# A change to a kernel

A Trainium2 kernel in raw Bass. Each change is traced through the code before it is run; then its result is given, and at the end why.

## The inputs

From the reference program:

~~~python
D_MODEL = 1024
BATCH = 1
SEQ = 256
DEPTH = 2
RMS_EPS = 1e-5
SSD_EXPAND = 2
SSD_INNER = SSD_EXPAND * D_MODEL
SSD_HEAD_DIM = 64
SSD_HEADS = SSD_INNER // SSD_HEAD_DIM
SSD_STATE = 128
SSD_GROUPS = 4
SSD_HPG = SSD_HEADS // SSD_GROUPS
SSD_CONV = 4
SSD_CHUNK = 128
SSD_CONV_CH = SSD_INNER + 2 * SSD_GROUPS * SSD_STATE
ATTN_HEAD_DIM = 128
ATTN_KV_HEADS = D_MODEL // ATTN_HEAD_DIM
ATTN_PATTERNS = ((128, 1), (512, 4), (2048, 16))
ATTN_N_PAT = len(ATTN_PATTERNS)
ATTN_Q_HEADS = ATTN_N_PAT * ATTN_KV_HEADS
ATTN_OUT = ATTN_KV_HEADS * ATTN_HEAD_DIM
ATTN_BLOCK = 128
ROPE_THETA = 500000.0
ROPE_DIM = ATTN_HEAD_DIM // 4
FFN_HIDDEN = -(-8 * D_MODEL // (3 * 256)) * 256
_SEGMENTS = (SSD_INNER, SSD_CONV_CH, SSD_HEADS, ATTN_Q_HEADS * ATTN_HEAD_DIM,
             ATTN_OUT, ATTN_OUT, D_MODEL, D_MODEL)
IN_SPLITS = tuple(int(s) for s in np.cumsum(_SEGMENTS)[:-1])
N_IN = int(sum(_SEGMENTS))
PLE_DIM = 256
MIX_WIDTH = D_MODEL
RET_HEAD_DIM = 128
def setup_inputs(seed=0):
    out = dict(first_inputs(seed))
    for name, value in second_inputs(seed + 1).items():
        if name != "x":
            out[name + "_2"] = value
    return out
def setup_inputs(seed=0):
    import zlib
    import numpy as np
    out = dict(_drawn_inputs(seed))
    spreads = {}
    factors = {'d_skip': 4.931,
     'ssd_norm': 2.779,
     'ret_norm_g_2': 5.82,
     'q_norm_g_2': 8.0,
     'k_norm_g_2': 8.0,
     'ple_norm_g_2': 4.488,
     'rel_bias_2': 6.977}
    for name, (base, spread) in spreads.items():
        noise = np.random.default_rng([zlib.crc32(name.encode()), seed]).standard_normal(out[name].shape)
        drawn = base * np.exp(spread * noise) if base else spread * noise
        out[name] = __import__('jax').numpy.asarray(drawn.astype(out[name].dtype))
    for name, factor in factors.items():
        out[name] = (out[name] * factor).astype(out[name].dtype)
    return out
~~~

## The kernel

This version passes the check below. Parts that the changes do not touch are left out, as marked.

~~~python
from contextlib import ExitStack
import numpy as np
import concourse.bass as bass
from concourse import mybir
F32 = mybir.dt.float32
F32R = mybir.dt.float32r
U16 = mybir.dt.uint16
ALU = mybir.AluOpType
ACT = mybir.ActivationFunctionType
AX = mybir.AxisListType
P = 128
D = 1024
KD = D // P
S = 256
T = S // P
L = 2
INNER, GROUPS, STATE = 2048, 4, 128
HEADS = 32
HPG = HEADS // GROUPS
HD = INNER // HEADS
TAPS = 4
FFN = 2816
KF = FFN // P
EPS1, EPS2 = 1e-5, 1e-6
NEG = -1e30
SCALE = float(P) ** -0.5
PATTERNS = ((128, 1), (512, 4), (2048, 16))
NPAT = len(PATTERNS)
BUCKETS, MAX_DIST = 32, 2048
REV = S + P
RING = 3
CH = 2048
W_COLS = 512
# ... lines 34 to 37 left out
DT_AT = 5120
NT1 = len(TILES1)
SSD_AT = 2 * NT1
ATT_AT = SSD_AT + INNER // 256
OUT_AT = ATT_AT + D // 256
GU_AT = OUT_AT + D // 256
NGU = FFN // 256
DOWN_AT = GU_AT + 2 * NGU
SINGLES = 4
DOWN_FULL = (KF - SINGLES) // 2
# ... lines 48 to 50 left out
FULL_AT = DOWN_AT + SINGLES
PAIRED1 = (OUT_AT - 1, GU_AT - 1, CHUNKS1 - 1)
QUARTERS = ((0, 0), (1, 0), (0, 1), (1, 1))
ACT_TILE = [sum(name[0] not in "xBC" for name in TILES1[:i + 1]) for i in range(NT1)]
VEC_TILE = [sum(name[0] in "xBC" for name in TILES1[:i + 1]) for i in range(NT1)]
# ... lines 56 to 58 left out
PLE_AT = 12
OUT2_AT = 2 * NT2 + 1
GATE_AT = OUT2_AT + D // 256
# ... lines 62 to 64 left out
C_MIX, C_FFN, C_CW, C_CB, C_SN = 0, 8, 16, 112, 136
C_DTB, C_AL, C_DS, C_WDT = 152, 184, 216, 248
N_PAR1 = C_WDT + KD * HEADS
C_NG, C_YW, C_QN, C_KN, C_FG, C_PT = 0, 8, 16, 17, 18, 26
N_PAR2 = C_PT + 2 * S
N_PAR = max(N_PAR1, N_PAR2)
K_ID, K_GAIN, K_TRI, K_LATER, K_STEPS, K_MASK = 0, 136, 144, 272, 400, 528
K_ROPE1 = K_MASK + NPAT * S
K_KDEC = K_ROPE1 + 2 * T * 32
K_HEAD = K_KDEC + 4
N_CONST1 = K_HEAD + HEADS
K_ROPE2 = 0
K_DECAY = K_ROPE2 + 2 * T * P
K_QPOW = K_DECAY + 4 * P
N_CONST2 = K_QPOW + 4 * P
VCH1, SCH1 = 70, 4
def tile_chunk(i):
    return 2 * i + (2 * i >= PLE_AT)
class Chain:
    def __init__(self, sem):
        self.sem, self.base, self.n = sem, 0, 0
    def start(self, base):
        self.base, self.n = base, 0
    def then(self, eng, ins):
        ins.then_inc(self.sem, 1)
        self.n += 1
        eng.wait_ge(self.sem, self.base + self.n)
class Signal:
    def __init__(self, sem, per):
        self.sem, self.per = sem, per
    def at(self, layer, n):
        return layer * self.per + n
def bc(ap, *shape):
    return ap.to_broadcast([P, *shape])
def build(nc, stream, pars, const1, const2, onehot, relb, final_g, ple_g, w_x, out, rev):
    ctx = ExitStack()
    with ctx:
        def sb(name, shape, dt=F32):
            return ctx.enter_context(nc.sbuf_tensor(name, shape, dt))
        def sem(name):
            return ctx.enter_context(nc.semaphore(name))
        W = sb("w_raw", [P, RING, CH])
        WH = sb("w_high", [P, RING, CH], F32R)
        WL = sb("w_low", [P, RING, CH], F32R)
# ... lines 109 to 125 left out
        X = sb("scratch", [P, 16384])
        ps = ctx.enter_context(nc.psum_tensor("ps", [P, 8, 512], F32))
# ... lines 128 to 136 left out
        at = [0]
        def cut(n, start=None):
            if start is None:
                start, at[0] = at[0], at[0] + n
            return X[:, start:start + n]
        def early(name, part, tile, n, dt=F32):
            at_byte = b_at + (part * 24 + tile) * S * 4
            return nc.alloc_sbuf_tensor_at(name, [P, n], dt, offset=at_byte)
# ... lines 145 to 148 left out
        EM = [early(f"ssd_decay{i}", 1, 16 + 4 * i, HPG * P)[:, :].rearrange("p (e l) -> p e l", e=HPG)
              for i in range(2)]
        DR = [early(f"decay_rows{t}", 1, 8 + 4 * t, HPG * P, F32R) for t in range(T)]
        def words(name, at_col, shape):
            return nc.alloc_sbuf_tensor_at(name, [P, *shape], U16, offset=x_at + at_col * 4)
        BC0 = cut(2048)
        BC = BC0.rearrange("p (j s) -> p j s", j=8)
        gate_s = BC0.rearrange("p (t n) -> p t n", t=T)
        Y0 = cut(2048)
        Y = [Y0[:, i * 1024:(i + 1) * 1024].rearrange("p (t n) -> p t n", t=T) for i in range(2)]
        gate_a = Y0.rearrange("p (t n) -> p t n", t=T)
        BTOK_AT = at[0]
# ... lines 161 to 164 left out
        Q_AT = at[0]
# ... lines 166 to 169 left out
        ac_words = [Q0[:, 1024 + i * 512:1536 + i * 512].bitcast(U16).rearrange("p (n h) -> p n h", h=2) for i in range(2)]
        act_half = [words(f"act_halves{i}", i * 512, [1024]) for i in range(2)]
        act_turn = [words(f"act_turned_halves{i}", 1024 + i * 512, [8, P]) for i in range(2)]
        actT = Q0[:, 2048:3072].rearrange("p (i n) -> p i n", i=2)
        actT_words = [Q0[:, 2048 + i * 512:2560 + i * 512].bitcast(U16).rearrange("p (n h) -> p n h", h=2) for i in range(2)]
        E_AT = at[0]
# ... lines 176 to 203 left out
        at[0] = 0
# ... lines 205 to 220 left out
        MV_AT = at[0]
# ... lines 222 to 225 left out
        ST_AT = at[0]
        sT = cut(1024).rearrange("p (t h n) -> p t h n", t=T, h=4)
        V2 = cut(2048)
        ev2 = [V2[:, i * 1024:(i + 1) * 1024].rearrange("p (t n) -> p t n", t=T) for i in range(2)]
# ... lines 230 to 233 left out
        ret_half = [words(f"ret_halves{n}", (ST_AT, MV_AT)[n], [2 * T * 512])[:, :] for n in range(2)]
# ... lines 235 to 247 left out
        def tiny(n):
            sat[0] += n
            return small[:, sat[0] - n:sat[0]]
# ... lines 251 to 285 left out
        def signal(name, per):
            return Signal(sem(name), per)
# ... lines 288 to 290 left out
        step_ps = signal("step_ps", 5)
        bc_ps = signal("bc_ps", 2)
        xt_ps = signal("xt_ps", GROUPS)
        row_ps = signal("row_ps", 2 * GROUPS)
        state_ps = signal("state_ps", GROUPS)
        yd_ps = signal("yd_ps", 2 * GROUPS)
        off_ps = signal("off_ps", GROUPS)
        yt_ps = signal("yt_ps", 2 * GROUPS)
        qk_ps = signal("qk_ps", 1)
        qk_split = signal("qk_split", 7)
        qk_turned = [signal("qk_turned0", 16 * 4), signal("qk_turned1", 16 * 3)]
        score_ps = signal("score_ps", 8)
        pt_ps = signal("pt_ps", 8)
        o_ps = signal("o_ps", 8)
        act_split = signal("act_split", NGU)
        act_turned = signal("act_turned", 16 * NGU)
        t0_done = signal("t0_done", 1)
        att_done = signal("att_done", 3)
        out_done = signal("out_done", 3)
        down_done = signal("down_done", 3)
        tile_out = signal("tile_out", ACT_TILE[-1])
        start_high = signal("start_high", 4)
        merged_high = signal("merged_high", 4)
        ffn_high = signal("ffn_high", 4)
        start_squared = signal("start_squared", 1)
        ffn_squared = signal("ffn_squared", 1)
        start_root = signal("start_root", 1)
        ffn_root = signal("ffn_root", 1)
        rinv_out = signal("rinv_out", 1)
        conv_first = signal("conv_first", 6)
        conv_act = signal("conv_act", 6)
# ... lines 322 to 336 left out
        act_whole = signal("act_whole", NGU)
# ... lines 338 to 369 left out
        act_rows = signal("act_rows", NGU)
# ... lines 371 to 375 left out
        ret_split = signal("ret_split", 2)
# ... lines 377 to 401 left out
        rotated = signal("rotated", 2)
# ... lines 403 to 428 left out
        XT = (2, 5, 8, 11)
        ZT = (6, 9, 12, 14)
        QK = (("k0", 3, 1, 15), ("q0", 7, 1, 21), ("q2", 10, 1, 27), ("q4", 13, 1, 33),
              ("k1", 17, 1, 44), ("q1", 19, 0, 46), ("q3", 20, 2, 46), ("q5", 21, 1, 47))
        QK_SPLIT = (12, 20, 26, 32, 42, 44, 46)
        QK_MERGE = (14, 24, 30, 34, 46, 47, 48)
        QK_LAST = 47
        CONV_AT = 4
        HEAD_AT = (36, 38, 40, 42, 48, 50, 52, 54)
        assert [TILES1.index(q[0]) for q in QK] == [q[1] for q in QK]
        assert all(TILES1[i] == f"x{g}" for g, i in enumerate(XT)) and all(TILES1[i] == f"z{g}" for g, i in enumerate(ZT))
        RET_SPLIT, RET_MERGE = (6, 8), (9, 11)
        def tok(t):
            return slice(t * P, (t + 1) * P)
        def four(ap):
            return ap.rearrange("p (j n) -> p j n", j=4)
        def words_of(ap):
            return ap.rearrange("p t n -> p (t n)").bitcast(U16).rearrange("p (n h) -> p n h", h=2)
        def half_of(i):
            return slice(i * 512, (i + 1) * 512)
        def part_of(w, c, i):
            return w[:, c, i * CH // 2:(i + 1) * CH // 2]
        @block.sync
        def _(sp):
            def load_h(q):
                t, i = QUARTERS[q]
                sp.dma_start(h[:, t, half_of(i)], w_x[t * P:(t + 1) * P, half_of(i)]).then_inc(h_loaded[q], 16)
            def load_rows(l, g, t):
                if g == 0:
                    sp.wait_ge(rows_masked.sem, rows_masked.at(l, 1))
                    sp.wait_ge(cumt_out.sem, cumt_out.at(l, 1))
                else:
                    sp.wait_ge(row_ps.sem, row_ps.at(l, 2 * (g - 1) + t + 1))
                n = t * 2 * HEADS + g * 2 * HPG
                sp.dma_start(DR[t][0:2, :].bitcast(F32), cumT[n:n + 2 * HPG, :].bitcast(F32)).then_inc(rows_loaded[t].sem, 16)
            def turn_qk(l, c):
                for n, at_c in enumerate(QK_SPLIT):
                    if c == at_c + 3:
                        sp.wait_ge(qk_split.sem, qk_split.at(l, n + 1))
                        sp.dma_start_transpose(qk_turn[n].rearrange("p (m r) -> p m r", r=P), qk_half[n])\
                            .then_inc(qk_turned[n % 2].sem, 16)
            def load(idx, slot, block, off, n):
                sp.wait_ge(split_done, idx + 1)
                sp.dma_start(W[:, slot, 0:n], stream[bass.ds(block * P, P), off:off + n]).then_inc(w_loaded[slot], 16)
            def load_half(c, i, loaded):
                sp.dma_start(part_of(W, c, i), stream[c * P:(c + 1) * P, i * CH // 2:(i + 1) * CH // 2]).then_inc(loaded, 16)
            load_h(0)
            load_h(1)
# ... lines 477 to 481 left out
            load_half(1, 1, w_loaded[1])
            sp.dma_start(par[:, :], pars[0:P, :]).then_inc(par_loaded, 16)
            for l in range(L):
                for c in range(1, 70):
# ... lines 486 to 488 left out
                    if l == 0 and c == 2:
                        sp.dma_start(con[:, K_TRI:N_CONST1], const1[:, K_TRI:N_CONST1]).then_inc(masks_loaded, 16)
                    for g, i in enumerate(XT):
                        for t in range(T):
                            if c == (13 if g == 0 else 2 * i + 6 + 2 * t):
                                load_rows(l, g, t)
                sp.wait_ge(ffn_weighted.sem, ffn_weighted.at(l, 4))
                sp.dma_start(par[:, :], pars[bass.ds((l + 1) * P, P), :]).then_inc(par_loaded, 16)
                for c in range(70, CHUNKS1 + 1):
                    k = c - DOWN_AT
                    if c < DOWN_AT:
                        load(l * CHUNKS1 + c, c % RING, l * BLOCKS1 + c, 0, CH)
                    elif c < FULL_AT:
                        load(l * CHUNKS1 + c, c % RING, l * BLOCKS1 + DOWN_AT + k // 2, k % 2 * D, D)
                    else:
                        load(l * CHUNKS1 + c, c % RING, l * BLOCKS1 + c - SINGLES // 2, 0, CH)
                    for j in range(NGU):
                        if c == GU_AT + 2 * j + 8:
                            sp.wait_ge(act_split.sem, act_split.at(l, j + 1))
                            sp.dma_start_transpose(act_turn[j % 2][:, :, :], act_half[j % 2][:, :]).then_inc(act_turned.sem, 16)
            sp.wait_ge(merged_rows.sem, merged_rows.at(L - 1, 4))
            sp.dma_start(M0, final_g).then_inc(final_loaded, 16)
            sp.dma_start(c2, const2).then_inc(tables_loaded, 16)
            sp.dma_start(rev_in[:, 0:REV], onehot).then_inc(rev_loaded, 16)
            sp.dma_start(rev_in[:, REV:REV + 4], relb).then_inc(rev_loaded, 16)
            for l in range(L):
                for c in range(l == 0, CHUNKS2):
                    k = l * CHUNKS2 + c
                    load(BASE2 + k, k % RING, L * BLOCKS1 + k, 0, CH)
                    for n in range(2):
                        if c == RET_SPLIT[n] + 3:
                            sp.wait_ge(ret_split.sem, ret_split.at(l, n + 1))
                            sp.dma_start_transpose(ret_back[n].rearrange("p (m r) -> p m r", r=P), ret_half[n])\
                                .then_inc(ret_turned[n].sem, 16)
                    if l + 1 < L and c == GATE_AT + 2:
                        sp.wait_ge(ret_weighted.sem, ret_weighted.at(l, T))
                        sp.dma_start(par[:, :], pars[bass.ds((l + L + 1) * P, P), :]).then_inc(par_loaded, 16)
            for q, (t, i) in enumerate(QUARTERS):
                sp.wait_ge(out_ready, q + 1)
                sp.dma_start(out[t * P:(t + 1) * P, half_of(i)], h[:, t, half_of(i)]).then_inc(stored, 16)
            sp.wait_ge(par_loaded, 2 * L * 16)
            sp.wait_ge(stored, 4 * 16)
        @block.tensor
        def _(pe):
            def products(o, hi, lo, whi, wlo, start, stop, **kw):
                nc.tensor.matmul(o, hi, whi, start=start, stop=False, **kw)
                nc.tensor.matmul(o, hi, wlo, start=False, stop=False, **kw)
                return nc.tensor.matmul(o, lo, whi, start=False, stop=stop, **kw)
            def turn(o, i):
                return nc.tensor.transpose(o, i, ident)
            pe.wait_ge(late_loaded, 16)
            def start_turn(l, q):
                t, i = QUARTERS[q]
                if l:
                    pe.wait_ge(start_h.sem, start_h.at(l - 1, q + 1))
                else:
                    pe.wait_ge(h_loaded[q], 16)
                if q >= 2:
                    pe.wait_ge(start_weighted.sem, start_weighted.at(l, q - 1))
                for j in range(4):
                    last = turn(ps[:, 4 + q % 2, tok(j)], h[:, t, tok(4 * i + j)])
                last.then_inc(start_cols.sem, 1)
            def merged_turn(l, q):
                t, i = QUARTERS[q]
                pe.wait_ge(merged_rows.sem, merged_rows.at(l, q + 1))
                for j in range(4):
                    last = turn(ps[:, 4 + q, tok(j)], rows[:, t, tok(4 * i + j)])
                last.then_inc(merged_cols.sem, 1)
            def ffn_turn(l, q):
                t, i = QUARTERS[q]
                pe.wait_ge(ffn_h.sem, ffn_h.at(l, q + 1))
                pe.wait_ge(merged_ready.sem, merged_ready.at(l, q + 1))
                for j in range(4):
                    last = turn(ps[:, 4 + q, tok(j)], h[:, t, tok(4 * i + j)])
                last.then_inc(ffn_cols.sem, 1)
# ... lines 564 to 737 left out
            def tiles_of(c):
                if c < ATT_AT:
                    return 2 * (c - SSD_AT), 2 * (c - SSD_AT) + 1
                if c < OUT_AT:
                    return 16 + 2 * (c - ATT_AT), 17 + 2 * (c - ATT_AT)
                if c < GU_AT:
                    return 2 * (c - OUT_AT), 2 * (c - OUT_AT) + 1
                if c < FULL_AT:
                    return (c - DOWN_AT,)
                return SINGLES + 2 * (c - FULL_AT), SINGLES + 2 * (c - FULL_AT) + 1
            def chunk(l, c):
# ... lines 749 to 796 left out
                    def wait_for(t, ks):
                        if ks[0] == 0:
                            pe.wait_ge(tile_out.sem, tile_out.at(l, ACT_TILE[-1] - 1 + t))
                        pe.wait_ge(y_ready.sem, y_ready.at(l, 2 * (ks[0] // 4) + t + 1))
                    by_rows(parts, (0, 1, 2, 3), bH, bL, 0, 15, wait_for, t0_done=t0_done)
                elif c < OUT_AT:
                    def wait_for(t, ks):
                        if ks[0] == 16:
                            pe.wait_ge(ssd_gated.sem, ssd_gated.at(l, t + 1))
                        pe.wait_ge(o_ready.sem, o_ready.at(l, ks[1] - 15))
# ... lines 807 to 811 left out
                    def wait_for(t, ks):
                        pe.wait_ge(merged_ready.sem, merged_ready.at(l, 2 * (ks[0] // 4) + t + 1))
# ... lines 814 to 818 left out
                elif c < DOWN_AT:
                    j, half = (c - GU_AT) // 2, (c - GU_AT) % 2
                    b = 2 * (j % 2)
                    if j >= 2 and half == 0:
                        pe.wait_ge(act_rows.sem, act_rows.at(l, j - 1))
                    for t in range(T):
                        if c in (GU_AT, GU_AT + 1):
# ... lines 826 to 833 left out
                else:
                    def wait_for(t, ks):
                        if c == DOWN_AT and t == 1:
                            pe.wait_ge(act_rows.sem, act_rows.at(l, NGU - 1))
                        pe.wait_ge(act_ready.sem, act_ready.at(l, ks[-1] // 2 + 1))
                    if c in PAIRED1:
# ... lines 840 to 850 left out
            def heads_to_cols(o, src):
                for hh in range(4):
                    for t in range(T):
                        last = turn(ps[:, o + hh // 2, (hh % 2) * S + t * P:(hh % 2) * S + (t + 1) * P], src[:, t, tok(hh)])
                return last
            def ret_turn(l):
                pe.wait_ge(mpt_out.sem, mpt_out.at(l, 1))
                for t in range(T):
                    pe.wait_ge(merged_rows.sem, merged_rows.at(L + l, t + 1))
                    for j in range(4):
                        last = turn(ps[:, 4 + t, tok(j)], rows2[:, t, tok(j)])
                    last.then_inc(merged_cols.sem, 1)
            def mem_turn(l):
                for t in range(T):
                    pe.wait_ge(merged_rows.sem, merged_rows.at(L + l, T + t + 1))
                    for j in range(4):
                        last = turn(ps[:, 4 + t, tok(j)], rows2[:, t, tok(4 + j)])
                    last.then_inc(merged_cols.sem, 1)
            def gate_turn(l, q):
                t, i = QUARTERS[q]
                pe.wait_ge(ffn_h.sem, ffn_h.at(L + l, q + 1))
                for j in range(4):
                    last = turn(ps[:, 4 + q, tok(j)], h[:, t, tok(4 * i + j)])
                last.then_inc(ffn_cols.sem, 1)
            def before2(l, c):
# ... lines 876 to 899 left out
                if c == 11:
                    pe.wait_ge(normed.sem, normed.at(l, 1))
                    pe.wait_ge(kv_out.sem, kv_out.at(l, 1))
                    heads_to_cols(4, ev2[1]).then_inc(mo_t_ps.sem, 1)
                if c == 12:
                    pe.wait_ge(normed.sem, normed.at(l, 2))
                    pe.wait_ge(s_decayed.sem, s_decayed.at(l, 1))
                    heads_to_cols(6, ev2[0]).then_inc(mo_t_ps.sem, 1)
                if c == 13:
                    pe.wait_ge(mo_t_out.sem, mo_t_out.at(l, 1))
# ... lines 910 to 980 left out
                    def wait_for(t, ks):
                        if ks[0] == 0:
                            pe.wait_ge(tile2_out.sem, tile2_out.at(l, NT2 - 1 + t))
                        if ks[0] < 4:
                            pe.wait_ge(merged_ready.sem, merged_ready.at(L + l, t + 1))
                        else:
                            pe.wait_ge(merged_ready.sem, merged_ready.at(L + l, T + t + 1))
# ... lines 988 to 993 left out
                    def wait_for(t, ks):
                        pe.wait_ge(ffn_ready.sem, ffn_ready.at(L + l, 2 * (ks[0] // 4) + t + 1))
# ... lines 996 to 1006 left out
        def _(act):
            chain = scalar_chain
            def done(l, c, base=0):
                act.wait_ge(products_done, l * CHUNKS1 + c + 1 + RING)
            def split_high(l, c):
                n = D if DOWN_AT <= c < FULL_AT else CH
                act.wait_ge(w_loaded[c % RING], (l * (CHUNKS1 // RING) + c // RING + 1) * 16)
                act.wait_ge(products_done, l * CHUNKS1 + c + 1)
                nc.scalar.activation(WH[:, c % RING, 0:n], W[:, c % RING, 0:n], ACT.Copy).then_inc(high_ready, 1)
            def squared(q):
                t, i = QUARTERS[q]
                return nc.scalar.activation(rows[:, t, half_of(i)], h[:, t, half_of(i)], ACT.Square,
                                            accum_out=squares4[:, q:q + 1])
            def high(q, src):
                t, i = QUARTERS[q]
                return nc.scalar.activation(uH[:, 4 * i:4 * i + 4, tok(t)], four(src), ACT.Copy)
            def start_to_high(l, q):
                act.wait_ge(start_weighted.sem, start_weighted.at(l, q + 1))
                high(q, colsF[:, q, :]).then_inc(start_high.sem, 1)
            def ffn_to_high(l, q):
                act.wait_ge(ffn_weighted.sem, ffn_weighted.at(l, q + 1))
                high(q, colsF[:, q, :]).then_inc(ffn_high.sem, 1)
            act.dma_start(con[:, 0:K_TRI], const1[:, 0:K_TRI]).then_inc(late_loaded, 16)
            act.wait_ge(set_up, 1)
            for l in range(L):
# ... lines 1032 to 1042 left out
                else:
                    start_to_high(l, 0)
                    start_to_high(l, 1)
                    act.wait_ge(half_loaded[0], 16)
                    nc.scalar.activation(part_of(WH, 0, 0), part_of(W, 0, 0), ACT.Copy).then_inc(half_high, 1)
                    act.wait_ge(w_loaded[0], 16)
                    nc.scalar.activation(part_of(WH, 0, 1), part_of(W, 0, 1), ACT.Copy).then_inc(high_ready, 1)
                    squared(0)
                    squared(1)
                    start_to_high(l, 2)
                    act.wait_ge(half_loaded[1], 16)
                    nc.scalar.activation(part_of(WH, 1, 0), part_of(W, 1, 0), ACT.Copy).then_inc(half_high, 1)
                start_to_high(l, 3)
                if l == 0:
                    act.wait_ge(w_loaded[1], 16)
                    nc.scalar.activation(part_of(WH, 1, 1), part_of(W, 1, 1), ACT.Copy).then_inc(high_ready, 1)
                if l:
                    act.wait_ge(start_h.sem, start_h.at(l - 1, 4))
# ... lines 1061 to 1066 left out
                act.wait_ge(step_ps.sem, step_ps.at(l, 1))
                nc.scalar.activation(dtT[0:2 * HEADS, :], ps[0:2 * HEADS, 4, 0:S], ACT.Copy).then_inc(dtt_out.sem, 1)
                act.wait_ge(step_ps.sem, step_ps.at(l, 2))
                nc.scalar.activation(rinv_rows, ps[:, 5, 0:S], ACT.Copy).then_inc(rinv_out.sem, 1)
                for c in range(4, CHUNKS1):
                    split_high(l, c)
# ... lines 1073 to 1136 left out
                    if c == 10:
                        act.wait_ge(step_ps.sem, step_ps.at(l, 5))
                        nc.scalar.activation(cumT[:, :], ps[:, 5, 0:P], ACT.Copy).then_inc(cumt_out.sem, 1)
                    if c == 10:
                        act.wait_ge(bc_ps.sem, bc_ps.at(l, 1))
                        nc.scalar.activation(btok, four(ps[:, 4, :]), ACT.Copy).then_inc(btok_out.sem, 1)
                    for n in range(7):
                        if c == QK_MERGE[n]:
# ... lines 1145 to 1158 left out
                    for g, i in enumerate(XT):
                        if c == 2 * i + 8:
                            act.wait_ge(state_ps.sem, state_ps.at(l, g + 1))
                            if g:
                                act.wait_ge(off_ps.sem, off_ps.at(l, g))
                            nc.scalar.activation(state, ps[:, 6, :], ACT.Copy).then_inc(state_out.sem, 1)
                        for t, at_c in ((0, 2 * i + 7), (1, 2 * i + 9)):
                            if c == at_c:
# ... lines 1167 to 1194 left out
                    for n, s in enumerate(HEAD_AT):
                        if c == s + 4:
                            act.wait_ge(pt_ps.sem, pt_ps.at(l, n + 1))
                            if n:
                                act.wait_ge(o_ps.sem, o_ps.at(l, n))
                            nc.scalar.activation(pT, ps[:, 7, 0:S + P], ACT.Copy).then_inc(pt_out.sem, 1)
                        if c == s + 5:
                            act.wait_ge(o_ps.sem, o_ps.at(l, n + 1))
                            nc.scalar.activation(bH[:, 16 + n, :], ps[:, 6, 0:S], ACT.Copy).then_inc(o_high.sem, 1)
                    if c in (OUT_AT, OUT_AT + 1):
                        for q in ((0, 1, 2) if c == OUT_AT else (3,)):
# ... lines 1206 to 1214 left out
                    if c == GU_AT + 1:
                        ffn_to_high(l, 3)
                    if c == GU_AT + 2:
                        act.wait_ge(ffn_h.sem, ffn_h.at(l, 4))
                        squared(2)
                        squared(3).then_inc(ffn_squared.sem, 1)
                    if c == GU_AT + 3:
                        act.wait_ge(ffn_sum.sem, ffn_sum.at(l, 1))
                        nc.scalar.activation(ssum, ssum, ACT.Sqrt, bias=eps1, scale=1.0 / D).then_inc(ffn_root.sem, 1)
                    for j in range(NGU):
                        if c == GU_AT + 2 * j + 4:
                            done(l, GU_AT + 2 * j + 1)
                            if j >= 2:
                                act.wait_ge(act_rows.sem, act_rows.at(l, j - 1))
                            if j == 0:
                                act.wait_ge(ffn_rinv.sem, ffn_rinv.at(l, 1))
                            b = 2 * (j % 2)
                            for t in range(T):
                                ins = nc.scalar.activation(sg[:, j % 2, t, :], ps[:, b + t, 0:256], ACT.Silu, scale=rinv_ff[:, t:t + 1])
                            ins.then_inc(gate_act.sem, 1)
                        if c == GU_AT + 2 * j + 5:
                            act.wait_ge(act_rows.sem, act_rows.at(l, j + 1))
                            nc.scalar.activation(act_half[j % 2][:, :].rearrange("p (h n) -> p h n", h=2),
                                                 ac_words[j % 2].rearrange("p n h -> p h n"), ACT.Copy).then_inc(act_split.sem, 1)
                        if c == GU_AT + 2 * j + 7:
                            act.wait_ge(act_turned.sem, act_turned.at(l, 16 * (j + 1)))
                            if j >= 2:
                                act.wait_ge(act_ready.sem, act_ready.at(l, j - 1))
                            nc.scalar.activation(actT_words[j % 2].rearrange("p n h -> p h n"),
                                                 act_turn[j % 2][:, :, :].rearrange("p (h m) n -> p h (m n)", h=2), ACT.Copy)\
                                .then_inc(act_whole.sem, 1)
                        if c == GU_AT + 2 * j + 8:
                            act.wait_ge(act_whole.sem, act_whole.at(l, j + 1))
                            nc.scalar.activation(bH[:, 2 * j:2 * j + 2, :], actT[:, j % 2, :].rearrange("p (i s) -> p i s", i=2),
                                                 ACT.Copy).then_inc(act_high.sem, 1)
                assert chain.n == SCH1, chain.n
            chain.start(L * SCH1)
            def split2_high(l, c):
                n = l * CHUNKS2 + c
                act.wait_ge(w_loaded[n % RING], ((BASE2 + n) // RING + 1) * 16)
                act.wait_ge(products_done, BASE2 + n + 1)
                nc.scalar.activation(WH[:, n % RING, :], W[:, n % RING, :], ACT.Copy).then_inc(high_ready, 1)
            def done2(l, c):
                act.wait_ge(products_done, l * CHUNKS2 + (BASE2 + c + 1 + RING))
            def squared_quarter(q):
                t, i = QUARTERS[q]
                return nc.scalar.activation(dump[q], h[:, t, half_of(i)], ACT.Square, accum_out=squares4[:, q:q + 1])
            def start2_to_high(l, q):
                act.wait_ge(start_weighted.sem, start_weighted.at(L + l, q + 1))
                high(q, cols2[:, q, :]).then_inc(start_high.sem, 1)
            def start2_squared(l, q):
                act.wait_ge(start_h.sem, start_h.at(L + l - 1, q + 1))
                squared_quarter(q).then_inc(squared2.sem, 1)
            def gate_to_high(l, q):
                act.wait_ge(ffn_cols.sem, ffn_cols.at(L + l, q + 1))
                high(q, ps[:, 4 + q, :]).then_inc(ffn_high.sem, 1)
            def gate_sigmoid(l, q):
                t, i = QUARTERS[q]
                if q < 3:
                    act.wait_ge(down_done.sem, down_done.at(L + l, q + 1))
                else:
                    done2(l, CHUNKS2 - 1)
                act.wait_ge(ffn_rinv.sem, ffn_rinv.at(L + l, 1))
                nc.scalar.activation(sg2[:, t, half_of(i)], ps[:, 2 * t + i, :], ACT.Sigmoid, scale=rinv_g[:, t:t + 1])\
                    .then_inc(gate2_out.sem, 1)
            def tile2(l, i):
# ... lines 1281 to 1287 left out
                if name == "mk":
                    act.wait_ge(ret_split.sem, ret_split.at(l, 2))
                elif name == "mq":
                    act.wait_ge(ret_split.sem, ret_split.at(l, 1))
                    act.wait_ge(kdec_ready.sem, kdec_ready.at(l, 1))
                elif name in ("rz", "mz"):
# ... lines 1294 to 1303 left out
            def emb_to_rows(l, t):
                if t == 0:
                    act.wait_ge(ple_done.sem, ple_done.at(l, 1))
                else:
                    done2(l, PLE_AT)
                act.wait_ge(qd_ready.sem, qd_ready.at(l, 1))
                nc.scalar.activation(emb[:, t, :], ps[:, 2 * t:2 * t + 2, :].rearrange("p b n -> p (b n)"), ACT.Copy)\
                    .then_inc(emb_out.sem, 1)
            for l in range(L):
# ... lines 1313 to 1334 left out
                for c in range(2, CHUNKS2):
# ... lines 1336 to 1341 left out
                    if c == 18:
                        act.wait_ge(mix_ps.sem, mix_ps.at(l, 5))
                        nc.scalar.activation(mpT0, four(ps[:, 5, :]), ACT.Copy)
                        nc.scalar.activation(mpT1, ps[:, 6:8, :].rearrange("p b (j s) -> p (b j) s", j=2), ACT.Copy).then_inc(mpt_out.sem, 1)
                        for t in range(T):
                            act.wait_ge(ret_weighted.sem, ret_weighted.at(l, t + 1))
                            nc.scalar.activation(uH[:, 0:4, tok(t)], four(cols2[:, 2 + t, :]), ACT.Copy).then_inc(merged_high.sem, 1)
                    if c == 19:
                        tile2(l, 7)
# ... lines 1351 to 1361 left out
                        act.wait_ge(start2_sum.sem, start2_sum.at(l, 2))
                        nc.scalar.activation(ssum, ssum, ACT.Sqrt, bias=eps2, scale=1.0 / D).then_inc(start2_root.sem, 1)
                    if c % 2 == 0 and 4 <= c <= 12:
                        tile2(l, c // 2 - 2)
                    if c == 5 and l == 0:
                        act.wait_ge(rev_ps, 1)
                        for b in range(2):
                            ins = nc.scalar.activation(rev_rows[:, 2 * b:2 * b + 2, :], ps[:, 4 + 2 * b:6 + 2 * b, 0:REV], ACT.Copy)
                        ins.then_inc(rev_out, 1)
                        act.wait_ge(rev_out, 1)
                        act.dma_start(rev, rev_rows.rearrange("p h j -> p (h j)")).then_inc(rev_stored, 16)
                    if c == 8 and l == 0:
                        act.wait_ge(rev_stored, 16)
                        act.dma_start(bias, bass.AP(rev.tensor, P - 1, [[4 * REV - 1, P], [REV, 4], [1, S]])).then_inc(bias_loaded, 16)
                    for n in range(2):
                        if c == RET_SPLIT[n]:
                            act.wait_ge(rotated.sem, rotated.at(l, n + 1))
                            nc.scalar.activation(ret_half[n].rearrange("p (h n) -> p h n", h=2),
                                                 words_of(ev2[n]).rearrange("p n h -> p h n"), ACT.Copy).then_inc(ret_split.sem, 1)
                        if c == RET_MERGE[n]:
                            act.wait_ge(ret_turned[n].sem, ret_turned[n].at(l, 16))
                            for t in range(T):
                                ins = nc.scalar.activation(
                                    (rkT, rqT)[n][:, :, tok(t)].bitcast(U16).rearrange("p j (r h) -> p h j r", h=2),
                                    ret_back[n].rearrange("p (h t j r) -> p h t j r", h=2, t=T, j=4)[:, :, t], ACT.Copy)
                            ins.then_inc(ret_t_out.sem, 1)
                    if c == 10:
                        act.wait_ge(mix_ps.sem, mix_ps.at(l, 1))
                        nc.scalar.activation(kvs, four(ps[:, 4, :]), ACT.Copy).then_inc(kv_out.sem, 1)
                    for n, at_c in enumerate((11, 13, 16)):
                        if c == at_c:
                            act.wait_ge(head_sum.sem, head_sum.at(l, n + 1))
                            nc.scalar.activation(head_ss[n], head_ss[n], ACT.Sqrt, bias=eps2, scale=1.0 / P).then_inc(head_root.sem, 1)
                    if c == 14:
# ... lines 1396 to 1407 left out
                    if c == 20:
                        for t in range(T):
                            act.wait_ge(merged_cols.sem, merged_cols.at(L + l, T + t + 1))
                            nc.scalar.activation(uH[:, 4:8, tok(t)], four(ps[:, 4 + t, :]), ACT.Copy).then_inc(merged_high.sem, 1)
                        for t in range(T):
                            act.wait_ge(emb_out.sem, emb_out.at(l, t + 1))
# ... lines 1414 to 1435 left out
        def _(pool):
            pool.wait_ge(late_loaded, 16)
            pool.wait_ge(masks_loaded, 16)
            nc.gpsimd.tensor_copy(steps_r[:, :], steps)
            nc.gpsimd.tensor_copy(tri_r[:, :], tri)
            nc.gpsimd.tensor_copy(later_r[:, :], later).then_inc(ones_ready, 1)
            for l in range(L):
                pool.wait_ge(step_ps.sem, step_ps.at(l, 1))
                pool.wait_ge(set_up, 1)
                for t in range(T):
                    ins = nc.gpsimd.tensor_tensor(out=DR[t][:, :].rearrange("p (e l) -> p e l", e=HPG),
                                                  in0=bc(con[:, K_ID + 1:K_ID + 1 + P].unsqueeze(1), HPG, P),
                                                  in1=bc(never.unsqueeze(2), HPG, P), op=ALU.mult)
                ins.then_inc(rows_masked.sem, 1)
                for n in range(7):
                    pool.wait_ge(roped.sem, roped.at(l, n + 1))
                    if n == 3:
                        pool.wait_ge(group_root.sem, group_root.at(l, 3))
                    if n == 4:
                        pool.wait_ge(state_out.sem, state_out.at(l, GROUPS))
                    if n == 6:
                        pool.wait_ge(qk_out.sem, qk_out.at(l, 5))
                    nc.gpsimd.tensor_copy(qk_half[n].rearrange("p (h n) -> p h n", h=2),
                                          words_of(ev[QK[n][2]]).rearrange("p n h -> p h n")).then_inc(qk_split.sem, 1)
            def by_head(a):
                return a.rearrange("p (h n) -> p h n", h=4)
            pool.wait_ge(tables_loaded, 16)
            for l in range(L):
                pool.wait_ge(rotated.sem, rotated.at(l, 1))
                nc.gpsimd.tensor_tensor(out=by_head(kdec), in0=by_head(ev2[0][:, 0, :]), in1=bc(kdec_c.unsqueeze(2), 4, P),
                                        op=ALU.mult).then_inc(kdec_ready.sem, 1)
                pool.wait_ge(ret_t_out.sem, ret_t_out.at(l, 2))
                nc.gpsimd.tensor_tensor(out=qdT, in0=rqT[:, :, P:S], in1=qpow, op=ALU.mult).then_inc(qd_ready.sem, 1)
        @block.vector
        def _(dve):
            chain = vector_chain
            def tt(o, a, b, op):
                return nc.vector.tensor_tensor(out=o, in0=a, in1=b, op=op)
            def split_low(l, c):
                n = D if DOWN_AT <= c < FULL_AT else CH
                dve.wait_ge(high_ready, l * CHUNKS1 + c + 1)
                tt(WL[:, c % RING, 0:n], W[:, c % RING, 0:n], WH[:, c % RING, 0:n].bitcast(F32), ALU.subtract).then_inc(split_done, 1)
            def quarter(q, of=(0, 1, 2, 3)):
                t, i = QUARTERS[q]
                return ps[:, of[2 * t + i], :]
            def start_add(l, q):
                t, i = QUARTERS[q]
                if q < 3:
                    dve.wait_ge(down_done.sem, down_done.at(l - 1, q + 1))
                else:
                    dve.wait_ge(products_done, l * CHUNKS1 + RING)
                nc.vector.scalar_tensor_tensor(out=h[:, t, half_of(i)], in0=quarter(q, (6, 7, 2, 3)), scalar=rinv_ff[:, t:t + 1],
                                               in1=h[:, t, half_of(i)], op0=ALU.mult, op1=ALU.add).then_inc(start_h.sem, 1)
            def weighted(q, src, gain):
                i = QUARTERS[q][1]
                return tt(four(colsF[:, q, :]), four(src), bc(gain[:, 4 * i:4 * i + 4].unsqueeze(2), 4, P), ALU.mult)
            def low(q, src):
                t, i = QUARTERS[q]
                u = uH[:, 4 * i:4 * i + 4, tok(t)].bitcast(F32)
                return tt(uL[:, 4 * i:4 * i + 4, tok(t)], four(src), u, ALU.subtract)
            def start_weigh(l, q):
                dve.wait_ge(start_cols.sem, start_cols.at(l, q + 1))
                weighted(q, ps[:, 4 + q % 2, :], par[:, C_MIX:C_MIX + KD] if l else gain0).then_inc(start_weighted.sem, 1)
            def start_low(l, q):
                dve.wait_ge(start_high.sem, start_high.at(l, q + 1))
                low(q, colsF[:, q, :]).then_inc(start_ready.sem, 1)
            def merge(l, q):
                t, i = QUARTERS[q]
                if q < 3:
                    dve.wait_ge(att_done.sem, att_done.at(l, q + 1))
                else:
                    dve.wait_ge(products_done, l * CHUNKS1 + OUT_AT + RING)
                chain.then(dve, tt(gate_a[:, t, half_of(i)], gate_a[:, t, half_of(i)], quarter(q), ALU.mult))
                tt(rows[:, t, half_of(i)], gate_a[:, t, half_of(i)], gate_s[:, t, half_of(i)], ALU.add).then_inc(merged_rows.sem, 1)
            def merged_low(l, q):
                dve.wait_ge(merged_high.sem, merged_high.at(l, q + 1))
                low(q, ps[:, 4 + q, :]).then_inc(merged_ready.sem, 1)
            def ffn_add(l, q):
                t, i = QUARTERS[q]
                if q < 3:
                    dve.wait_ge(out_done.sem, out_done.at(l, q + 1))
                else:
                    dve.wait_ge(products_done, l * CHUNKS1 + GU_AT + RING)
                tt(h[:, t, half_of(i)], h[:, t, half_of(i)], quarter(q), ALU.add).then_inc(ffn_h.sem, 1)
            def ffn_weigh(l, q):
                dve.wait_ge(ffn_cols.sem, ffn_cols.at(l, q + 1))
                weighted(q, ps[:, 4 + q, :], par[:, C_FFN:C_FFN + KD]).then_inc(ffn_weighted.sem, 1)
            def ffn_low(l, q):
                dve.wait_ge(ffn_high.sem, ffn_high.at(l, q + 1))
                low(q, colsF[:, q, :]).then_inc(ffn_ready.sem, 1)
# ... lines 1526 to 1555 left out
            for l in range(L):
# ... lines 1557 to 1601 left out
                def two(a):
                    return a.rearrange("p (t n) -> p t n", t=T)
                for c in range(4, CHUNKS1):
# ... lines 1605 to 1674 left out
                        def heads(a):
                            return a.rearrange("p (e d) -> p e d", e=HPG)
# ... lines 1677 to 1788 left out
                    for j in range(NGU):
                        if c == GU_AT + 2 * j + 4:
                            dve.wait_ge(gate_act.sem, gate_act.at(l, j + 1))
                            if j >= 2:
                                dve.wait_ge(act_split.sem, act_split.at(l, j - 1))
                            b = 2 * (j % 2)
                            for t in range(T):
                                ins = tt(ac[:, j % 2, :, t, :], sg[:, j % 2, t, :].rearrange("p (k n) -> p k n", k=2),
                                         ps[:, b + t, 256:512].rearrange("p (k n) -> p k n", k=2), ALU.mult)
                            ins.then_inc(act_rows.sem, 1)
                        if c == GU_AT + 2 * j + 8:
                            dve.wait_ge(act_high.sem, act_high.at(l, j + 1))
# ... lines 1801 to 1804 left out
            def heads8(a):
                return a.rearrange("p t (h n) -> p t h n", h=4)
            def by_head(a):
                return a.rearrange("p (t h) -> p t h", t=T)
            def split2_low(l, c):
                n = l * CHUNKS2 + c
                dve.wait_ge(high_ready, BASE2 + n + 1)
                tt(WL[:, n % RING, :], W[:, n % RING, :], WH[:, n % RING, :].bitcast(F32), ALU.subtract).then_inc(split_done, 1)
            def gate_add(l, q, ready):
                t, i = QUARTERS[q]
                dve.wait_ge(emb_ready.sem, emb_ready.at(l, 1))
                dve.wait_ge(gate2_out.sem, gate2_out.at(l, q + 1))
                chain.then(dve, tt(sg2[:, t, half_of(i)], sg2[:, t, half_of(i)], emb[:, t, half_of(i)], ALU.mult))
                tt(h[:, t, half_of(i)], h[:, t, half_of(i)], sg2[:, t, half_of(i)], ALU.add).then_inc(ready, 1)
            def start2_add(l, q):
                if l:
                    gate_add(l - 1, q, start_h.sem)
                else:
                    start_add(L, q)
            def start2_weigh(l, q):
                i = QUARTERS[q][1]
                dve.wait_ge(start_cols.sem, start_cols.at(L + l, q + 1))
                tt(four(cols2[:, q, :]), four(ps[:, 4 + q % 2, :]), bc(gains[:, 4 * i:4 * i + 4].unsqueeze(2), 4, P), ALU.mult)\
                    .then_inc(start_weighted.sem, 1)
            def start2_low(l, q):
                dve.wait_ge(start_high.sem, start_high.at(L + l, q + 1))
                low(q, cols2[:, q, :]).then_inc(start_ready.sem, 1)
            def out2_add(l, q):
                t, i = QUARTERS[q]
                if q < 3:
                    dve.wait_ge(out_done.sem, out_done.at(L + l, q + 1))
                else:
                    dve.wait_ge(products_done, l * CHUNKS2 + (BASE2 + GATE_AT + RING))
                if l:
                    ins = tt(h[:, t, half_of(i)], h[:, t, half_of(i)], quarter(q), ALU.add)
                else:
                    ins = nc.vector.scalar_tensor_tensor(out=h[:, t, half_of(i)], in0=h[:, t, half_of(i)], scalar=fix[:, t:t + 1],
                                                         in1=quarter(q), op0=ALU.mult, op1=ALU.add)
                ins.then_inc(ffn_h.sem, 1)
            def gate_low(l, q):
                dve.wait_ge(ffn_high.sem, ffn_high.at(L + l, q + 1))
                low(q, ps[:, 4 + q, :]).then_inc(ffn_ready.sem, 1)
            def normalised(l, n, src):
                dve.wait_ge(head_root.sem, head_root.at(l, n + 1))
                chain.then(dve, nc.vector.reciprocal(head_ss[n], head_ss[n]))
                return tt(heads8(src), heads8(src), bc(by_head(head_ss[n]).unsqueeze(3), T, 4, P), ALU.mult)
            dve.wait_ge(tables_loaded, 16)
            for l in range(L):
# ... lines 1853 to 1868 left out
                for c in range(2, CHUNKS2):
# ... lines 1870 to 1883 left out
                    if c == 17:
                        dve.wait_ge(tile2_out.sem, tile2_out.at(l, NT2 - 1))
                        for t in range(T):
                            tt(rows2[:, t, 0:512], rt[:, t, :], ev2[1][:, t, :], ALU.mult).then_inc(merged_rows.sem, 1)
                    if c == 18:
                        for t in range(T):
# ... lines 1890 to 1936 left out
                    for n, at_c in enumerate((5, 7)):
                        if c == at_c:
                            dve.wait_ge(tile2_out.sem, tile2_out.at(l, n + 1))
                            half = P // 2
                            for t in range(T):
# ... lines 1942 to 1945 left out
                                ins = tt(xx, xx, rr, ALU.add)
                            ins.then_inc(rotated.sem, 1)
                    if c == 12:
                        dve.wait_ge(mix_ps.sem, mix_ps.at(l, 2))
# ... lines 1950 to 1957 left out
                    for n, at_c in enumerate((11, 13)):
                        if c == at_c:
                            normalised(l, n, ev2[1 - n]).then_inc(normed.sem, 1)
                    for n, at_c in enumerate((13, 14)):
                        if c == at_c:
# ... lines 1963 to 2018 left out
    def table(theta, width):
        half = width // 2
        inv = np.float32(theta) ** (-np.arange(half, dtype=np.float32) / np.float32(half))
        ang = (pos[:, None] * inv.astype(np.float32)[None, :]).astype(np.float32)
        c, s = np.cos(ang), np.sin(ang)
        both = [np.concatenate([c, c], 1), np.concatenate([-s, s], 1)]
        return [b.reshape(T, P, width).transpose(1, 0, 2).reshape(P, T * width) for b in both]
# ... lines 2026 to 2043 left out
def by_tile(w, start):
    t = w[:, start:start + 512].reshape(2, 4, P, 512)
    return t.transpose(0, 2, 1, 3).reshape(2, P, CH)
def by_rows(w):
    return w.reshape(-1, 2, P, D).transpose(0, 2, 1, 3).reshape(-1, P, CH)
def by_pairs(w):
    t = w.reshape(2, 4, P, 2, NGU, 256).transpose(4, 0, 2, 1, 3, 5)
    return t.reshape(2 * NGU, P, CH)
def columns(v):
    return v.reshape(-1, P).T
# ... lines 2054 to 2096 left out
def kernel(**inputs):
    import concourse.bacc as bacc
    from concourse.bass_utils import run_bass_kernel_spmd
    arrays = lay_out({k: np.asarray(v) for k, v in inputs.items()})
    nc = bacc.Bacc("TRN2", target_bir_lowering=False, num_devices=1, dynamic_dma_scratch_size=1024)
    args = {n: nc.dram_tensor(f"in_{n}", a.shape, F32, kind="ExternalInput").ap() for n, a in arrays.items()}
    out = nc.dram_tensor("out", (S, D), F32, kind="ExternalOutput").ap()
    rev = nc.dram_tensor("rev", (P, 4 * REV), F32, kind="Internal").ap()
    args["w_x"] = args.pop("x")
    build(nc, out=out, rev=rev, **args)
    r = run_bass_kernel_spmd(nc, [{f"in_{n}": a for n, a in arrays.items()}], core_ids=[0])
    return r.results[0]["out"].reshape(1, S, D)
~~~

## The check

Each version is built for the chip and then run in the instruction-level simulator with its race detector on. The run must end, and the outputs must be finite and agree with the reference within bounds. A version can fail by a data race, a semaphore race, a deadlock, NaN or inf, wrong values, a read of memory that it has not written, or a refusal by the build. The simulator fills memory that was never written with NaN and refuses most reads of bytes that still belong to an earlier tile.

## Change 1, to the kernel above

~~~diff
--- before.py
+++ after.py
@@ -1232,10 +1232,6 @@
                             for t in range(T):
                                 ins = nc.scalar.activation(sg[:, j % 2, t, :], ps[:, b + t, 0:256], ACT.Silu, scale=rinv_ff[:, t:t + 1])
                             ins.then_inc(gate_act.sem, 1)
-                        if c == GU_AT + 2 * j + 5:
-                            act.wait_ge(act_rows.sem, act_rows.at(l, j + 1))
-                            nc.scalar.activation(act_half[j % 2][:, :].rearrange("p (h n) -> p h n", h=2),
-                                                 ac_words[j % 2].rearrange("p n h -> p h n"), ACT.Copy).then_inc(act_split.sem, 1)
                         if c == GU_AT + 2 * j + 7:
                             act.wait_ge(act_turned.sem, act_turned.at(l, 16 * (j + 1)))
                             if j >= 2:
@@ -1457,6 +1453,12 @@
                         pool.wait_ge(qk_out.sem, qk_out.at(l, 5))
                     nc.gpsimd.tensor_copy(qk_half[n].rearrange("p (h n) -> p h n", h=2),
                                           words_of(ev[QK[n][2]]).rearrange("p n h -> p h n")).then_inc(qk_split.sem, 1)
+                for j in range(NGU):
+                    pool.wait_ge(act_rows.sem, act_rows.at(l, j + 1))
+                    if j >= 2:
+                        pool.wait_ge(act_turned.sem, act_turned.at(l, 16 * (j - 1)))
+                    nc.gpsimd.tensor_copy(act_half[j % 2][:, :].rearrange("p (h n) -> p h n", h=2),
+                                          ac_words[j % 2].rearrange("p n h -> p h n")).then_inc(act_split.sem, 1)
             def by_head(a):
                 return a.rearrange("p (h n) -> p h n", h=4)
             pool.wait_ge(tables_loaded, 16)
~~~

### Trace

1. Hunk 1 (ScalarE, first chunk loop) removes the block at `c == GU_AT + 2 * j + 5`: its wait on `act_rows` j+1, its copy `ac_words[j % 2]` to `act_half[j % 2]`, and its `act_split` increment. Hunk 2 (GpSimd, end of each layer's first loop) adds NGU = 11 copies with the same operands and increment, waiting on `act_rows` j+1 and, for j >= 2, on `act_turned.at(l, 16 * (j - 1))`. Slots are j % 2; one semaphore, `act_turned`, serves all transposes.

2. Are the operands legal on GpSimd? Both are U16 and lie in the bytes of `X`, which is SBUF; `ac_words` is a bitcast of `Q0`. The copy never touches PSUM, and each element keeps its partition. It has the form of the `qk_half` copy beside it. Nothing fails here.

3. Who writes the source before it is read? VectorE writes `ac[:, j % 2]` and increments `act_rows`; GpSimd waits j+1. For j = 2, VectorE overwrites slot 0 only after `act_split.at(l, j - 1)` = 1, which now follows the GpSimd copy of j = 0. For j = 10 it waits for 9, the copy of j = 8. The source is ordered both ways.

4. Can GpSimd block? Its seven `qk_half` copies come first in its queue, then j = 0..10. Copy 2 needs `act_turned` 16 from transpose 0, which needs `act_split` 1 from copy 0. Copy 10 needs 144, which transposes 0..8 supply. The next layer's `step_ps` wait comes after these. The printed edges form no cycle.

5. Is `act_half` reuse covered by count? Transpose j-2 last read slot j % 2; transposes 0..j-2 contribute 16(j-1) in all. For j = 2 that is 16, for j = 6 it is 80, for j = 10 it is 144. The number is right if transposes finish one after another. That premise needs testing.

6. What enforced it before? On ScalarE at c = G + 2j + 5 (G = `GU_AT`), the ascending `for j` loop ran the merge of j-1, at `GU_AT + 2 * (j - 1) + 7`, before the split of j. That merge waits on `act_turned.at(l, 16 * j)`. Thus `act_split` j+1 followed completion of transpose j-1, and SP could not issue transpose j earlier. Only one transpose was outstanding on `act_turned`. Removing the block removed this inherited ordering.

7. Does the new code restore it? GpSimd copies 0 and 1 have no `act_turned` wait, so `act_split` can reach 2 from `act_rows` 1 and 2 alone. SP issues transpose 0 in iteration G+8 and transpose 1 in G+10, both with `.then_inc(act_turned.sem, 16)`. Between them SP has only the loads' `split_done` waits and `act_split.at(l, 2)`; neither is a wait on transpose 0.

8. Might the weight ring close it indirectly? With three slots, load G+10 needs the low split of G+7, which needs ScalarE's `split_high(l, G+7)`. The merge of j = 0 belongs to the same iteration G+7, but the printed `split_high` precedes it. VectorE's first `act_high` wait for j = 0 is in iteration G+8. VectorE's `split_low` call site is left out; as named by chunk, it needs nothing later than `high_ready` of G+7. The printed ring edges do not require transpose 0 to finish before transpose 1 issues.

9. What can meet the waits then? ScalarE's merge of j = 0 waits for 16 on `act_turned`. Transposes 0 and 1 may both be contributing, for example 12 from the first and 4 from the second. The Trainium skill's DMA page says completion is not FIFO per issuing engine, and that two DMAs in flight on one semaphore can fill a count before the earlier has landed. It advises one semaphore per in-flight slot.

10. Middle and last trips: transpose 5 needs `act_split` 6, whose copy needs only 16 × 4 = 64, so transpose 4 may be outstanding; the merge of j = 4 waiting for 80 is ambiguous. For transpose 10, copy 10 needs 144, so transpose 9 may be outstanding against the merge's 160. GpSimd's own wait for 16 at j = 2 has the same ambiguity. By contrast `qk_turned[n % 2]` and `ret_turned[n]` alternate semaphores.

11. Consequences of an early pass would be a read of `act_turn[0]` before transpose 0 has landed, and an overwrite of `act_half[0]` still being read. Both follow from the ambiguous wait, so the semaphore fault comes first. The remaining uncertainty is the left-out VectorE placement. The forecast is a semaphore race on `act_turned`, first at transposes 0 and 1 of layer 0.

Verdict before the run: it fails with a semaphore race (chance of passing: 9 in 100).

### Result

The version failed with a semaphore race.

~~~text
SemaphoreRace: SP (I-285) increments semaphore 125:act_turned from 16 to 32 and is not ordered after Activation (I-9547)'s wait for it >= 16, which can be met by SP (I-279) (incremented it to 16) and also by this update: on hardware the wait may pass after either.
~~~

## Trying a fix

Steps 7 and 9 found it: I-279 is transpose 0, I-285 transpose 1, and I-9547 ScalarE's merge wait for 16. The repair must order each transpose after its predecessor's increments; the new GpSimd wait, one transpose too lax, is the nearest place.

~~~diff
--- before.py
+++ after.py
@@ -1456,6 +1456,6 @@
                 for j in range(NGU):
                     pool.wait_ge(act_rows.sem, act_rows.at(l, j + 1))
-                    if j >= 2:
-                        pool.wait_ge(act_turned.sem, act_turned.at(l, 16 * (j - 1)))
+                    if j:
+                        pool.wait_ge(act_turned.sem, act_turned.at(l, 16 * j))
                     nc.gpsimd.tensor_copy(act_half[j % 2][:, :].rearrange("p (h n) -> p h n", h=2),
                                           ac_words[j % 2].rearrange("p n h -> p h n")).then_inc(act_split.sem, 1)
~~~

Copy j now waits for transposes 0 to j-1, so `act_split` j+1 and transpose j follow every increment that the merge of j-1 counts. Transpose j-1 is issued two SP iterations earlier and needs only copy j-1, so no cycle appears. Reuse of `act_turn[j % 2]` rests on the weight ring, likely through `split_low` of G+2j+5, after ScalarE's `act_whole` j-1 wait. The left-out VectorE placement remains the main risk. Chance of passing: 88 in 100.

The patched version passed the check.

The pass confirms the forecast for the simulator (the patched version was not run on a chip). The patch cures the fault: the copy stays on GpSimd, and consecutive transposes give up their overlap.

"The repair must order each transpose after its predecessor's increments" holds for one semaphore whose waits count only the earlier transposes, as here; alternating two, as `qk_turned` does, also serves. "Needs only copy j-1" omits `sp.wait_ge(split_done, idx + 1)`. The `split_low` placement was guessed.

## Why change 1 failed

The deciding rule is in the message and on the Trainium skill's DMA page: two DMAs in flight that share a semaphore can fill a count before the first has landed. Before the change, ScalarE's queue put the merge of j-1, with its wait for 16·j, ahead of split j. By that page a chip could show the fault too: the merge could read `act_turn[0]` before it has landed (not run).

The trace in hindsight. Steps 6 and 7 decided it, and step 9 named the very wait for 16. Rechecked: copy 5 waits for 64, copy 10 for 144, and the merges of j = 4 and 9 for 80 and 160, as stated. Step 8 rested partly on the left-out `split_low` call site; the message settles that doubt, since no ordering was found between I-285 and the wait. Step 11's overwrite of `act_half[0]` would come through GpSimd's ambiguous wait; in the patched version copy j waits for 16·j, and no later transpose can help to fill that count. Step 10's later trips are not named by the message.

To carry over. When a producer's copy moves to another engine, list the waits that preceded it in the old engine's queue. If DMAs share a semaphore and a wait counts only the earlier of them, check that the next one still cannot issue before that wait, or another on whichever engine, has seen the earlier ones' full count.
